# A change to a kernel

A Trainium2 kernel in Tile. Each change is traced through the code before it is run; then its result is given, and at the end why.

## The inputs

From the reference program:

~~~python
D_MODEL = 1024
BATCH = 1
SEQ = 2048
DEPTH = 1
HEAD_DIM = 64
N_HEADS_A = 8
N_KV_A = 2
N_HEADS_B = 8
N_KV_B = 2
WIDTH_A = N_HEADS_A * HEAD_DIM
WIDTH_B = N_HEADS_B * HEAD_DIM
MIX_WIDTH = WIDTH_A + WIDTH_B
Q_BLOCK = 128
WINDOW = 128
GRID_W = 64
ROPE_THETA = 10000.0
EPS = 1e-6
D_FF = ((8 * D_MODEL + 3 * 256 - 1) // (3 * 256)) * 256
IN_COLS = (N_HEADS_A + 2 * N_KV_A + N_HEADS_B + 2 * N_KV_B) * HEAD_DIM
SPLITS = tuple(int(s) for s in np.cumsum([WIDTH_A, N_KV_A * HEAD_DIM, N_KV_A * HEAD_DIM,
                                           WIDTH_B, N_KV_B * HEAD_DIM])[:])
kernel_name = "hybrid_axial_global_windowed_sink_gqa_encoder"
_drawn_inputs = setup_inputs
def setup_inputs(seed: int = 0) -> dict:
    key = jax.random.key(seed)
    ks = jax.random.split(key, 16)
    f32 = jnp.float32
    def gain(k, n):
        return 1.0 + 0.05 * jax.random.normal(k, (DEPTH, n), f32)
    def dense(k, fan_in, fan_out):
        return jax.random.normal(k, (DEPTH, fan_in, fan_out), f32) * fan_in ** -0.5
    return {
        "x": jax.random.normal(ks[0], (BATCH, SEQ, D_MODEL), f32),
        "norm_mix_pre": gain(ks[1], D_MODEL),
        "w_in": dense(ks[2], D_MODEL, IN_COLS),
        "q_norm_a": gain(ks[3], HEAD_DIM),
        "k_norm_a": gain(ks[4], HEAD_DIM),
        "sink_b": 0.5 * jax.random.normal(ks[5], (DEPTH, N_HEADS_B), f32),
        "group_norm_a": gain(ks[6], WIDTH_A),
        "group_norm_b": gain(ks[7], WIDTH_B),
        "w_out": dense(ks[8], MIX_WIDTH, D_MODEL),
        "norm_mix_post": gain(ks[9], D_MODEL),
        "norm_ffn_pre": gain(ks[10], D_MODEL),
        "w_gate": dense(ks[11], D_MODEL, D_FF),
        "w_up": dense(ks[12], D_MODEL, D_FF),
        "w_down": dense(ks[13], D_FF, D_MODEL),
        "norm_ffn_post": gain(ks[14], D_MODEL),
    }
def setup_inputs(seed=0):
    import zlib
    import numpy as np
    out = dict(_drawn_inputs(seed))
    spreads = {}
    factors = {'sink_b': 8.0}
    for name, (base, spread) in spreads.items():
        noise = np.random.default_rng([zlib.crc32(name.encode()), seed]).standard_normal(out[name].shape)
        drawn = base * np.exp(spread * noise) if base else spread * noise
        out[name] = __import__('jax').numpy.asarray(drawn.astype(out[name].dtype))
    for name, factor in factors.items():
        out[name] = (out[name] * factor).astype(out[name].dtype)
    return out
~~~

## The kernel

This version passes the check below. Parts that the changes do not touch are left out, as marked.

~~~python
from contextlib import ExitStack
import numpy as np
import concourse.bass as bass
import concourse.tile as tile
from concourse import mybir
from concourse.masks import make_identity
from concourse._compat import with_exitstack
F32 = mybir.dt.float32
F32R = mybir.dt.float32r
AF = mybir.ActivationFunctionType
ALU = mybir.AluOpType
AX = mybir.AxisListType
PSUM = bass.MemoryType.PSUM
DRAM = bass.MemoryType.DRAM
P = 128
S = 2048
D = 1024
NT = S // P
NK = D // P
HD = 64
DFF = 2816
NFF = DFF // P
CH = 512
NCH = S // CH
TPC = CH // P
EPS = 1e-6
SAFE_SCORE = 40.0
AHEAD = 3
LATE = 2
HP = 0
GAP = 400
LAG = AHEAD + LATE + 7
POOL_KT = tuple(k for k in range(NT) if k not in (7, 14, 15))
DVE_HI = ()
PREP_NS = 500
P1W = 18000
MX_NS = 200
TAILW = 18000
KV_NS = 3500
ES_ROW = 96
B0 = 432
BLAG = 2
PB = 2
GU_ORDER = (1, 6, 2, 7, 5, 4, 3)
FX_P = (1, 6)
W_BUFS = 5
WD_BUFS = 18
TAIL = 3
XR = 3
def f32(ap):
    return ap.bitcast(F32)
def r32(ap):
    return ap.bitcast(F32R)
ROWS = (slice(0, HD), slice(HD, P))
def mix(*streams):
    live = [[0.0, total, gen] for total, gen in streams]
    while live:
        s = min(live, key=lambda e: e[0] / e[1])
        try:
            s[0] += next(s[2])
        except StopIteration:
            live.remove(s)
def chain(*gens):
    for g in gens:
        yield from g
class Layer:
    def __init__(self, ctx, tc, ins, out):
# ... lines 68 to 71 left out
        dram = ctx.enter_context(tc.tile_pool(name="dram", bufs=1, space=DRAM))
        def scratch(name, shape, n):
            return [dram.tile(shape, F32, name=f"{name}{i}") for i in range(n)]
# ... lines 75 to 85 left out
        cp = ctx.enter_context(tc.tile_pool(name="const", bufs=1))
        self.sm = ctx.enter_context(tc.tile_pool(name="small", bufs=3))
        self.ident = cp.tile([P, P], F32, name="ident")
        make_identity(nc, self.ident)
        self.z1 = cp.tile([P, P], F32R, name="z1")
        nc.vector.memset(f32(self.z1)[:, 0:HD], 0.0)
        nc.vector.memset(f32(self.z1)[:, HD:P], 1.0)
        self.ones2 = cp.tile([P, 2], F32, name="ones2")
        nc.vector.memset(self.ones2, 1.0)
        self.mhalf = cp.tile([P, 16], F32, name="mhalf")
        nc.vector.memset(self.mhalf, -0.5)
        self.sink_b = cp.tile([P, 8], F32, name="sink_b")
        self.sink_c = cp.tile([8, 1], F32, name="sink_c")
        self.flag = cp.tile([1, 1], mybir.dt.int32, name="flag")
        self.gg = cp.tile([P, 8], F32, name="gg")
        self.gpre = cp.tile([P, NK], F32, name="gpre")
        self.gf = cp.tile([P, NK], F32, name="gf")
    def pool(self, name, bufs=1, side="left", psum=False):
        kw = {"space": PSUM} if psum else {}
        c = ExitStack()
        p = c.enter_context(self.tc.tile_pool(name=name, bufs=bufs, side=side, reuse_waits="tile", **kw))
        return p, c.close
    def load(self, dst, src, eng=None):
        (eng or self.nc.sync).dma_start(out=dst, in_=src)
    def bcast_row(self, dst, src):
        self.load(dst, src.partition_broadcast(P))
    def rsqrt(self, out, ssq, n, w):
        nc = self.nc
        ms = self.sm.tile([P, 16], F32, tag="ms", name="ms")
        nc.vector.tensor_scalar(ms[:, :w], ssq, 1.0 / n, EPS, op0=ALU.mult, op1=ALU.add)
        nc.gpsimd.tensor_tensor(out, ms[:, :w], self.mhalf[:, :w], op=ALU.pow)
    def bank(self, pool, tag, bufs=1):
        return pool.tile([P, 512], F32, tag=tag, bufs=bufs, name=tag)
    def mm_bank(self):
        return self.bank(self.ps, "mm", 3)
    def run(self):
        nc, tc = self.nc, self.tc
        self.ps, close_ps = self.pool("ps", psum=True)
        self.bp, close_b = self.pool("bp", 2)
        ps_p, close_pp = self.pool("ps_p", psum=True, side="right")
        self.ps_p = ps_p
        self.wp, close_wp = self.pool("wp", 2)
        self.wq, close_wq = self.pool("wq", 1, side="right")
        self.load(self.gpre, self.i["norm_mix_pre"].rearrange("(k p) -> p k", p=P))
        self.xts, self.pre, self.nat = {}, {}, {}
# ... lines 131 to 136 left out
        for g in (self.prep(0), self.prep(1)):
            for _ in g:
                pass
        mix((2 * 15552, self.proj((0, 1))), (24000, self.wait(20000, self.prep(2))))
        for t in range(2, NT):
            b = []
            last = t == NT - 1
            if t == 2:
                b += [self.heads(0), self.late_rope(1), self.heads(1)]
            else:
                if t >= 3 and not last:
                    b += [self.battn(t - 3), self.bfin(t - 3)]
                b += [self.heads(t - 1)]
            b += [self.prep(t + 1)] if t + 1 < NT else []
            if not last:
                b += [self.bmax(t - 2)]
            mix((15552, self.proj((t,))), (P1W, chain(*b)))
        close_wq()
        close_pp()
        close_kv = self.open_kv()
        self.load_kv(0)
        b = [self.battn(NT - 4), self.bfin(NT - 4), self.bmax(NT - 3), self.battn(NT - 3), self.bfin(NT - 3),
             self.heads(NT - 1)]
        for _ in chain(*b):
            pass
        close_wp()
        close_a = self.open_a(False)
        tail = chain(self.bmax(NT - 2), self.battn(NT - 2), self.bfin(NT - 2),
                     self.bmax(NT - 1), self.battn(NT - 1), self.bfin(NT - 1))
        mix((TAILW, tail), (36000, self.take(32 + LAG)), (36000, self.rest_kv()))
        close_b()
        self.rest(close_a, close_kv, close_ps)
        reg = nc.values_load(self.flag[0:1, 0:1], min_val=0, max_val=1)
        with tc.If(reg > 0):
            self.general()
    def general(self):
        self.ps, close_ps = self.pool("ps", psum=True)
        close_kv = self.open_kv()
        for q in range(NT // 4):
            self.load_kv(q)
        close_a = self.open_a(True)
        self.shifts()
        for _ in self.take(32 + LAG):
            pass
        self.rest(close_a, close_kv, close_ps)
    def open_a(self, general):
        self.shifted = general
        self.ap, close_a = self.pool("ap", 2, side="right")
        self.ps_a, self.close_pa = self.pool("ps_a", psum=True, side="right")
        self.stream = self.attn()
        self.unit = 0
        return close_a
    def rest(self, close_a, close_kv, close_ps):
        self.op, close_op = self.pool("op", 2)
        self.load_w_out()
        self.ffn_consts(self.op)
        early = {6 + (i * 8) // 8: i for i in range(8)}
        for t in range(1, NT):
            side = [self.outproj(t - 1)]
            if t in early:
                side.append(self.ffn_prep(early[t], lambda: self.op.tile([P, D], F32, tag="xr", bufs=XR, name="xr"),
                                          lambda: self.bank(self.ps_a, "ow")))
            mix((33000, self.take(32 * t + 32 + LAG)), (11300 + 9 * GAP + 8 * PREP_NS * (len(side) - 1), chain(*side)))
        for _ in self.take(1 << 30):
            pass
        close_a()
        close_kv()
        close_ps()
        self.wg = self.i["w_gate"].rearrange("(k p) n -> p k n", p=P)
        self.wu = self.i["w_up"].rearrange("(k p) n -> p k n", p=P)
        self.fx, close_fx = self.pool("fx", side="right")
        self.ps_g, close_g = self.pool("ps_g", psum=True)
        self.ngu = 0
        for _ in self.outproj(NT - 1):
            pass
        close_op()
        self.close_pa()
        self.fl, close_fl = self.pool("fl")
        self.ps_h, close_h = self.pool("ps_h", psum=True, side="right")
        self.ffn_consts(self.fl)
        NJ = NFF // 2
        for c in range(2):
            X = {}
            def sweep(c=c, X=X):
                for j in range(NJ):
                    yield from self.gate_up(c, j, X, j == 0)
            if c == 0:
                prep = chain(*(self.ffn_prep(t, self.st, self.gu_bank) for t in range(8, NT)))
                mix((NJ * 56 * 648, sweep()), (8 * 9 * PREP_NS, self.wait(3000, prep)))
            else:
                for _ in sweep():
                    pass
        close_fl()
        close_fx()
        self.fd, close_fd = self.pool("fd", side="right")
        self.gfp = self.fd.tile([P, D], F32, tag="gfp", bufs=1, name="gfp")
        self.bcast_row(self.gfp, self.i["norm_ffn_post"])
        self.down()
        close_fd()
        close_h()
        close_g()
    def wait(self, ns, gen):
        yield ns
        yield from gen
    def small_consts(self):
        nc = self.nc
        gains = self.sm.tile([1, 2, HD], F32, tag="gains", bufs=1, name="gains")
        big = self.sm.tile([1, 4], F32, tag="big", bufs=1, name="big")
# ... lines 245 to 258 left out
    def b_consts(self):
        nc, bp = self.nc, self.bp
        self.G = self.wp.tile([P, 2, 2, HD], F32, tag="G", bufs=1, name="G")
# ... lines 262 to 266 left out
        self.band = bp.tile([P, 3 * P], F32, tag="band", bufs=1, name="band")
# ... lines 268 to 272 left out
        self.VB = [bp.tile([P, 2, 2, P], F32R, tag=f"VB{r}", bufs=1, name=f"VB{r}") for r in range(self.NR)]
        self.K2B = [bp.tile([HD + 1, 2, P], F32R, tag=f"K2B{r}", bufs=1, name=f"K2B{r}") for r in range(self.NR)]
# ... lines 275 to 278 left out
        self.va = [self.wp.tile([P, 2, 192], F32R, tag=f"va{r}", bufs=1, name=f"va{r}") for r in range(1)]
        self.K2A = [self.wp.tile([HD + 1, 2, P], F32R, tag=f"K2A{r}", bufs=1, name=f"K2A{r}") for r in range(1)]
# ... lines 281 to 284 left out
    def load_w_in(self, k0, k1):
        nc, wp = self.nc, self.wp
        w_in = self.i["w_in"].rearrange("(k p) n -> p k n", p=P)
        if k0 == 0:
            self.w_hi = self.wq.tile([P, NK, 1536], F32R, tag="w_hi", bufs=1, name="w_hi")
            self.w_lo = self.wq.tile([P, NK, 1536], F32R, tag="w_lo", bufs=1, name="w_lo")
        for k in range(k0, k1):
            for n in range(3):
                raw = self.bp.tile([P, 512], F32, tag=("pf", "ph", "pl")[n], bufs=(2, PB, PB)[n], name="wraw")
                if n < 2:
# ... lines 295 to 297 left out
                    srcs = [raw[:, g * 256:(g + 1) * 256].rearrange("p (q d) -> p q d", d=HD) for g in range(2)]
                else:
                    self.load(raw.rearrange("p (a c) -> p a c", a=2),
                              w_in[:, k].rearrange("p (a c) -> p a c", a=2)[:, :, 512:768])
# ... lines 302 to 307 left out
    def load_x(self, t):
        if t < NT and t not in self.xts:
            if t == 1:
                x_t = self.wp.tile([P, 2, 640], F32, tag="nat", bufs=1, name="x_t")
                x_t = x_t.rearrange("p a b -> p (a b)")[:, 0:D]
            else:
                x_t = self.wp.tile([P, D], F32, tag="x", bufs=1, name="x_t")
            self.load(x_t, self.i["x"][t * P:(t + 1) * P, :])
            self.xts[t] = x_t
    def prep(self, t):
# ... lines 318 to 320 left out
        tab = wp.tile([P, 4, HD], F32, tag="tab", name="tab")
        self.load(tab, self.i["rope"][t * P:(t + 1) * P])
        hl = []
        for h in range(2):
            tp = self.bank(self.ps, "oo", 2) if t == 2 else self.mm_bank()
            for k in range(4):
                nc.tensor.transpose(out=tp[:, k * P:(k + 1) * P],
                                    in_=x_t[:, (h * 4 + k) * P:(h * 4 + k + 1) * P], identity=self.ident)
            xh = wp.tile([P, 4, P], F32R, tag="xh", bufs=4, name="xh")
            xl = wp.tile([P, 4, P], F32R, tag="xl", bufs=4, name="xl")
# ... lines 331 to 335 left out
        ssq = sm.tile([P, 1], F32, tag="ssq", name="ssq")
        nc.scalar.activation(x_t, x_t, AF.Square, accum_out=ssq)
        rstd = sm.tile([P, 2], F32, tag="rstd", name="rstd")
        self.rsqrt(rstd[:, 0:1], ssq, D, 1)
        nc.vector.tensor_scalar(rstd[:, 1:2], rstd[:, 0:1], 0.125, None, op0=ALU.mult)
        TA = wp.tile([P, 2, 2, HD], F32, tag="TA", bufs=2, name="TA")
# ... lines 342 to 344 left out
    def proj(self, tiles):
        nc = self.nc
        pq = {}
        for j, t in enumerate(tiles):
            pq[t] = [self.bank(self.ps_p, "pp", 3) if j == 0 else self.mm_bank() for _ in range(3)]
        for k in range(NK):
            for j, (wn, first, last) in enumerate(((0, True, False), (1, False, False), (0, False, True))):
                w = (self.w_hi, self.w_lo)[wn]
                for t in tiles:
                    lhs = self.pre[t][0][k // 4][j // 2][:, k % 4, :]
                    for n in range(3):
                        nc.tensor.matmul(pq[t][n], lhsT=lhs, rhs=w[:, k, n * 512:(n + 1) * 512],
                                         start=(k == 0 and first), stop=(k == NK - 1 and last))
                    yield 648
        for j, t in enumerate(tiles):
            self.evac(t, pq[t])
            if j == 0:
                self.rope(t)
    def evac(self, t, pq):
        nc = self.nc
        rstd = self.pre[t][1]
        nat = self.wp.tile([P, 2, 640], F32, tag="nat", bufs=1, name="nat")
        kv = pq[2].rearrange("p (a b) -> p a b", a=2)
# ... lines 368 to 378 left out
    def late_rope(self, t):
        self.rope(t)
        return
        yield
    def rope(self, t):
# ... lines 384 to 388 left out
        sq = wp.tile([P, 640], F32, tag="rs", bufs=1, name="sq")
        nc.scalar.activation(sq, a, AF.Square)
        ss = sm.tile([P, 10], F32, tag="ss", name="ss")
        nc.vector.tensor_reduce(ss, sq.rearrange("p (h d) -> p h d", d=HD), axis=AX.X, op=ALU.add)
        f = sm.tile([P, 10], F32, tag="f", name="f")
        self.rsqrt(f, ss, HD, 10)
        res = []
        for grp in (1, 0):
# ... lines 397 to 399 left out
            rc = wp.tile([P, 640], F32, tag=f"rc{grp}", bufs=1, name="rc")
            rs = wp.tile([P, 640], F32, tag="rs", bufs=1, name="rs")
            rc3 = rc.rearrange("p (h d) -> p h d", d=HD)
            rs3 = rs.rearrange("p (h d) -> p h d", d=HD)
            if grp == 0:
                parts = ((slice(0, 8), TA[:, 0, 0, :], TA[:, 0, 1, :]), (slice(8, 10), TA[:, 1, 0, :], TA[:, 1, 1, :]))
            else:
                parts = ((slice(0, 10), tab[:, 2, :], tab[:, 3, :]),)
            for hs, C, Sn in parts:
# ... lines 409 to 412 left out
                nc.vector.tensor_tensor(rs3[:, hs, 32:64], src[:, hs, 0:32],
                                        Sn[:, 32:64].unsqueeze(1).broadcast_to([P, n, 32]), op=ALU.mult)
            nc.vector.tensor_tensor(rc, rc, rs, op=ALU.add)
            res.append(rc3)
        self.roped = res[::-1]
    def heads(self, t):
        nc, wp, bp = self.nc, self.wp, self.bp
        ra, rb = self.roped
        RA = wp.tile([P, 2, 512], F32R, tag="RA", bufs=1, name="RA")
        RB = bp.tile([P, 2, 512], F32R, tag="RB", bufs=3, name="RB")
        tk = self.mm_bank()[:, 0:2 * P].rearrange("p (a c) -> p a c", a=2)
        for j, src in ((1, rb), (0, ra)):
            nc.tensor.transpose(out=tk[:, j, :], in_=src[:, 8:10, :].rearrange("p h d -> p (h d)"),
                                identity=self.ident)
        K1A = wp.tile([P, 2, P], F32R, tag="K1A", bufs=1, name="K1A")
        K2A = self.K2A[0]
        k2b = self.K2B[t % self.NR]
        dst = []
        for s in ((t - 4) // 4, t // 4, (t + 4) // 4):
            pos = t - (4 * s - 1)
            if 0 <= s < NT // 4 and 0 <= pos < 6:
                if s not in self.K1B:
                    self.K1B[s] = bp.tile([P, 2, 6 * P], F32R, tag="K1B", bufs=2, name="K1B")
                dst.append(self.K1B[s][:, :, pos * P:(pos + 1) * P])
        for g in range(2):
            for h in range(2):
                for d in dst:
                    nc.scalar.activation(d[ROWS[h], g, :], tk[ROWS[g], 1, :], AF.Copy)
                nc.scalar.activation(K1A[ROWS[h], g, :], tk[ROWS[g], 0, :], AF.Copy)
            nc.vector.tensor_tensor(k2b[0:HD, g, :], tk[ROWS[g], 1, :], f32(dst[0])[ROWS[g], g, :], op=ALU.subtract)
            nc.vector.tensor_tensor(K2A[0:HD, g, :], tk[ROWS[g], 0, :], f32(K1A)[ROWS[g], g, :], op=ALU.subtract)
        self.load(self.K1D[t // 4][t % 4], f32(K1A))
        self.load(self.K2D[t // 4][t % 4], f32(K2A))
        yield 218
        for src, R in ((rb, RB), (ra, RA)):
            tp = self.mm_bank()
            for p in range(4):
                nc.tensor.transpose(out=tp[:, p * P:(p + 1) * P],
                                    in_=src[:, 2 * p:2 * p + 2, :].rearrange("p h d -> p (h d)"), identity=self.ident)
            for g in range(2):
                nc.scalar.activation(R[ROWS[g], g, :], tp[ROWS[g]], AF.Copy)
                nc.vector.tensor_tensor(R[ROWS[1 - g], g, :], tp[ROWS[g]], f32(R)[ROWS[g], g, :], op=ALU.subtract)
            yield 436
        self.load(self.QA[t], f32(RA))
        self.RB[t] = RB
    def kwin(self, t, kb):
        pos = kb - (4 * (t // 4) - 1)
        return self.K1B[t // 4][:, :, pos * P:(pos + 1) * P]
    def bmax(self, t):
        nc, bp, sm = self.nc, self.bp, self.sm
        RB = self.RB[t]
        R2 = bp.tile([ES_ROW + 2, 2, 512], F32R, tag="R2B", bufs=1, name="R2B")
        for g in range(2):
            self.load(f32(R2)[0:HD, g, :], f32(RB)[ROWS[g], g, :])
        self.R2B[t] = R2
        lo = 1 if t == 0 else 0
        hi = 2 if t == NT - 1 else 3
        n = (hi - lo) * P
        s0 = (t % 4 + lo) * P
        seg = self.K1B[t // 4]
        mx = sm.tile([P, 8], F32, tag="mx", name="mx")
        for h in range(8):
            g, p = h // 4, h % 4
            sc = self.mm_bank()
            nc.tensor.matmul(sc[:, 0:n], lhsT=RB[:, g, p * P:(p + 1) * P], rhs=seg[:, g, s0:s0 + n],
                             start=True, stop=True)
            nc.vector.tensor_tensor_reduce(out=sc[:, 0:n], in0=sc[:, 0:n], in1=self.band[:, lo * P:hi * P],
                                           op0=ALU.add, op1=ALU.max, scale=1.0, scalar=-3.0e38,
                                           accum_out=mx[:, h:h + 1])
            yield 163
        nc.vector.tensor_tensor(mx, mx, self.sink_b, op=ALU.max)
        yield MX_NS
        tp = self.mm_bank()
        nc.tensor.transpose(out=tp[0:8, 0:P], in_=mx, identity=self.ident)
        mr = bp.tile([8, P], F32R, tag="mr", bufs=1, name="mr")
        nc.scalar.activation(mr, tp[0:8, 0:P], AF.Copy, scale=-1.0)
        es = bp.tile([8, P], F32, tag="es", bufs=1, name="es")
        nc.scalar.activation(es, f32(mr), AF.Exp, bias=self.sink_c)
        eh = bp.tile([8, 2, P], F32R, tag="eh", bufs=1, name="eh")
        nc.scalar.activation(eh[:, 0, :], es, AF.Copy)
        nc.vector.tensor_tensor(eh[:, 1, :], es, f32(eh)[:, 0, :], op=ALU.subtract)
        self.load(f32(R2)[HD:HD + 1].rearrange("o g (p c) -> o (g p) c", p=4), f32(mr))
        for j in range(2):
            self.load(f32(R2)[ES_ROW + j:ES_ROW + j + 1].rearrange("o g (p c) -> o (g p) c", p=4), f32(eh)[:, j, :])
        yield 109
    def battn(self, t):
        nc, bp = self.nc, self.bp
        RB, R2 = self.RB.pop(t), self.R2B.pop(t)
        kbs = [kb for kb in (t - 1, t, t + 1) if 0 <= kb < NT]
        units = [(g, kb) for g in range(2) for kb in kbs]
        oT = bp.tile([P, 512], F32, tag="oT", bufs=1, name="oT")
        den = bp.tile([P, 512], F32, tag="den", bufs=1, name="den")
        pend, O = {}, {}
        for u in range(len(units) + BLAG):
            if u < len(units):
                g, kb = units[u]
                sc = self.mm_bank()
                nc.tensor.matmul(sc, lhsT=self.kwin(t, kb)[:, g, :], rhs=RB[:, g, :], start=True, stop=False)
                nc.tensor.matmul(sc, lhsT=self.K2B[kb % self.NR][:, g, :], rhs=R2[0:HD + 1, g, :], start=False, stop=True)
                pf = bp.tile([P, 512], F32, tag="pf", bufs=2, name="pf")
                nc.scalar.activation(pf, sc, AF.Exp)
                if kb != t:
                    sg = 1 if kb > t else -1
                    pv = pf.rearrange("p (h c) -> p h c", h=4)
                    nc.gpsimd.affine_select(out=pv, in_=pv, pattern=[[0, 4], [sg, P]], compare_op=ALU.is_ge,
                                            fill=0.0, base=0, channel_multiplier=-sg)
                ph = bp.tile([P, 512], F32R, tag="ph", bufs=PB, name="ph")
                pl = bp.tile([P, 512], F32R, tag="pl", bufs=PB, name="pl")
                nc.scalar.activation(ph, pf, AF.Copy)
                nc.vector.tensor_tensor(pl, pf, f32(ph), op=ALU.subtract)
                pend[u] = ph, pl
                yield 432 if u >= BLAG else B0
            if u >= BLAG:
                g, kb = units[u - BLAG]
                ph, pl = pend.pop(u - BLAG)
                f, l = kb == kbs[0], kb == kbs[-1]
                if f:
                    O[g] = self.bank(self.ps, "oo", 2)
                V = self.VB[kb % self.NR]
                nc.tensor.matmul(O[g], lhsT=V[:, g, 0, :], rhs=ph, start=f, stop=False)
                nc.tensor.matmul(O[g], lhsT=V[:, g, 1, :], rhs=ph, start=False, stop=False)
                nc.tensor.matmul(O[g], lhsT=V[:, g, 0, :], rhs=pl, start=False, stop=False)
                if l:
                    nc.tensor.matmul(O[g], lhsT=self.z1[ES_ROW:ES_ROW + 2, :], rhs=R2[ES_ROW:ES_ROW + 2, g, :],
                                     start=False, stop=True)
                    nc.scalar.activation(den[ROWS[g]], O[g][HD:P], AF.Copy)
                    nc.scalar.activation(oT[ROWS[g]], O[g][0:HD], AF.Copy)
                yield 648
        self.bend = oT, den
    def bfin(self, t):
        oT, den = self.bend
        for j in range(4):
            self.normalize(oT, den, j)
            yield 200
        self.load(self.OB[t], oT)
    def open_kv(self):
        self.kv, close_kv = self.pool("kv", 2, side="right")
        ap = self.kv
        self.K1 = ap.tile([P, NT, 2, P], F32R, tag="K1", bufs=1, name="K1")
        self.K2 = ap.tile([HD + 1, NT, 2, P], F32R, tag="K2", bufs=1, name="K2")
        self.V = ap.tile([P, NT, 2, 192], F32R, tag="V", bufs=1, name="V")
        self.qt, self.fin = {}, {}
        self.nxy, self.ns = 0, 0
        self.load_q(0)
        return close_kv
    def load_kv(self, q):
        ts = slice(4 * q, 4 * q + 4)
        self.load(f32(self.K1)[:, ts], self.K1D[q].rearrange("t p g c -> p t g c"))
        self.load(f32(self.K2)[:, ts], self.K2D[q].rearrange("t p g c -> p t g c"))
        self.load(f32(self.V)[:, ts], self.VD[q].rearrange("t p g c -> p t g c"))
    def rest_kv(self):
        for q in range(1, NT // 4):
            self.load_kv(q)
            yield KV_NS
    def shifts(self):
        nc, ap, sm = self.nc, self.ap, self.sm
        for t in range(NT):
            RA = [ap.tile([P, 512], F32R, tag="pha", bufs=6, name="RAs") for g in range(2)]
            for g in range(2):
                self.load(f32(RA[g]), self.QA[t][:, g, :])
            mx = sm.tile([P, 8, 4], F32, tag="mx4", name="mx4")
            for h in range(8):
                g, p = h // 4, h % 4
                for q in range(4):
                    sc = self.mm_bank()
                    nc.tensor.matmul(sc.rearrange("p (t c) -> p t c", t=4), lhsT=RA[g][:, p * P:(p + 1) * P],
                                     rhs=self.K1[:, 4 * q:4 * q + 4, g, :], start=True, stop=True)
                    nc.vector.tensor_reduce(mx[:, h, q:q + 1], sc, axis=AX.X, op=ALU.max)
            m1 = sm.tile([P, 8], F32, tag="mx", name="m1")
            nc.vector.tensor_reduce(m1, mx, axis=AX.X, op=ALU.max)
            tp = self.mm_bank()
            nc.tensor.transpose(out=tp[0:8, 0:P], in_=m1, identity=self.ident)
            mr = sm.tile([8, P], F32R, tag="mrs", bufs=1, name="mrs")
            nc.scalar.activation(mr, tp[0:8, 0:P], AF.Copy, scale=-1.0)
            self.load(self.SH[t], f32(mr))
        self.load_shift(0)
    def load_q(self, t):
        if t >= NT or t in self.qt:
            return
        R1 = self.kv.tile([P, 2, 512], F32R, tag="R1", name="R1")
        R2 = self.kv.tile([HD + 1, 2, 512], F32R, tag="R2", name="R2")
        self.load(f32(R1), self.QA[t])
        for g in range(2):
            self.load(f32(R2)[0:HD, g, :], self.QA[t][ROWS[g], g, :])
        self.qt[t] = R1, R2
        if t > 0 and self.shifted:
            self.load_shift(t)
    def load_shift(self, t):
        self.load(f32(self.qt[t][1])[HD:HD + 1].rearrange("o g (p c) -> o (g p) c", p=4),
                  self.SH[t].rearrange("(o h) c -> o h c", o=1))
    def s_bank(self, t):
        if t == 0:
            return self.mm_bank()
        self.ns += 1
        return self.bank(self.ps_a, "a1") if self.ns % 4 == 0 else self.mm_bank()
    def xy_banks(self, t):
        if t == 0:
            return [self.bank(self.ps_a, "a1"), self.bank(self.ps_a, "a2")]
        r = []
        for _ in range(2):
            r.append(self.bank(self.ps_a, "a2") if self.nxy % 3 == 2 else self.bank(self.ps, "oo", 2))
            self.nxy += 1
        return r
    def take(self, stop):
        while self.unit < stop:
            try:
                with self.tc.high_priority(offset=HP):
                    c = next(self.stream)
            except StopIteration:
                return
            yield c
    def normalize(self, o, den, j):
        cs = slice(j * P, (j + 1) * P)
        self.nc.vector.reciprocal(den[:, cs], den[:, cs])
        self.nc.vector.tensor_tensor(o[:, cs], o[:, cs], den[:, cs], op=ALU.mult)
    def attn(self):
        nc, ap = self.nc, self.ap
        units = [(t, g, kt) for t in range(NT) for g in range(2) for kt in range(NT)]
        pend, acc, XY, out, later, norm = {}, {}, {}, {}, {}, {}
        for u in range(len(units) + AHEAD + LATE + 6):
            self.unit = u
            if u < len(units):
                t, g, kt = units[u]
                if g == 0 and kt == 8:
                    self.qt.pop(t - 1, None)
                    self.load_q(t + 1)
                R1, R2 = self.qt[t]
                sc = self.s_bank(t)
                nc.tensor.matmul(sc, lhsT=self.K1[:, kt, g, :], rhs=R1[:, g, :], start=True, stop=False)
                n = HD + 1 if self.shifted else HD
                nc.tensor.matmul(sc, lhsT=self.K2[0:n, kt, g, :], rhs=R2[0:n, g, :], start=False, stop=True)
                nc.scalar.activation(sc, sc, AF.Exp)
                ph = ap.tile([P, 512], F32R, tag="pha", bufs=6, name="pha")
                pl = ap.tile([P, 512], F32R, tag="pla", bufs=4, name="pla")
                if kt in DVE_HI:
                    nc.vector.tensor_copy(ph, sc)
                else:
                    nc.scalar.activation(ph, sc, AF.Copy)
                nc.vector.tensor_tensor(pl, sc, f32(ph), op=ALU.subtract)
                if kt in POOL_KT:
                    a = acc.get((t, g))
                    if a is None:
                        acc[t, g] = ph
                    elif a.dtype == F32R:
                        acc[t, g] = ap.tile([P, 512], F32, tag="acc", name="acc")
                        nc.gpsimd.tensor_tensor(acc[t, g], f32(a), f32(ph), op=ALU.add)
                    else:
                        nc.gpsimd.tensor_tensor(a, a, f32(ph), op=ALU.add)
                pend[u] = ph, pl
                yield 432
            if 0 <= u - AHEAD < len(units):
                t, g, kt = units[u - AHEAD]
                ph, pl = pend.pop(u - AHEAD)
                f, l = kt == 0, kt == NT - 1
                if f:
                    XY[t, g] = self.xy_banks(t)
                X, Y = XY[t, g]
                nc.tensor.matmul(X, lhsT=self.V[:, kt, g, 0:P], rhs=ph, start=f, stop=l)
                nc.tensor.matmul(Y, lhsT=self.V[:, kt, g, HD:192], rhs=pl, start=f, stop=False)
                if kt not in POOL_KT:
                    nc.tensor.matmul(Y, lhsT=self.z1, rhs=ph, start=False, stop=False)
                if l:
                    if g == 0:
                        out[t] = (ap.tile([P, 512], F32, tag="oa", bufs=2, name="oa"),
                                  ap.tile([P, 512], F32, tag="dena", bufs=1, name="dena"))
                    oa = out[t][0]
                    nc.scalar.activation(oa[ROWS[g]], X[HD:P], AF.Copy)
                    nc.vector.tensor_tensor(oa[ROWS[g]], X[0:HD], oa[ROWS[g]], op=ALU.add)
                    later[u + LATE] = t, g
                yield 432
            if u in later:
                t, g = later.pop(u)
                oa, den = out[t]
                X, Y = XY.pop((t, g))
                a = acc.pop((t, g))
                ah = ap.tile([P, 512], F32R, tag="aha", bufs=1, name="aha")
                al = ap.tile([P, 512], F32R, tag="ala", bufs=1, name="ala")
                nc.scalar.activation(ah, a, AF.Copy)
                nc.vector.tensor_tensor(al, a, f32(ah), op=ALU.subtract)
                nc.tensor.matmul(Y, lhsT=self.z1, rhs=ah, start=False, stop=False)
                nc.tensor.matmul(Y, lhsT=self.z1, rhs=al, start=False, stop=True)
                nc.scalar.activation(den[ROWS[g]], Y[HD:P], AF.Copy)
                nc.vector.tensor_tensor(oa[ROWS[g]], Y[0:HD], oa[ROWS[g]], op=ALU.add)
                if g == 1:
                    norm[u + 1] = t, oa, den, 0
                yield 432
            if u in norm:
                t, oa, den, j = norm.pop(u)
                self.normalize(oa, den, j)
                if j < 3:
                    norm[u + 1] = t, oa, den, j + 1
                else:
                    self.fin[t] = oa
    def load_w_out(self):
        nc, op = self.nc, self.op
        self.wo_hi = op.tile([P, 8, D], F32R, tag="wo_hi", bufs=1, name="wo_hi")
        self.wo_lo = op.tile([P, 8, D], F32R, tag="wo_lo", bufs=1, name="wo_lo")
        for j in range(8):
            raw = op.tile([P, D], F32, tag="xr", bufs=XR, name="woraw")
            for h in range(2):
                r0 = 512 * (j // 4) + 256 * h + HD * (j % 4)
                self.load(raw[ROWS[h]], self.i["w_out"][r0:r0 + HD])
            nc.scalar.activation(self.wo_hi[:, j], raw, AF.Copy, scale=self.gg[:, j:j + 1])
            nc.vector.scalar_tensor_tensor(self.wo_lo[:, j], raw, self.gg[:, j:j + 1], f32(self.wo_hi[:, j]),
                                           op0=ALU.mult, op1=ALU.subtract)
    def outproj(self, t):
        nc, op, sm = self.nc, self.op, self.sm
        ob = op.tile([P, 512], F32, tag="ob", bufs=1, name="ob")
        self.load(ob, self.OB[t])
        gs = self.bank(self.ps_a, "ow")
        hl = []
        for j, o in ((1, ob), (0, self.fin.pop(t))):
            h_ = op.tile([P, 512], F32R, tag="oh", name="oh")
            l_ = op.tile([P, 512], F32R, tag="ol", name="ol")
# ... lines 727 to 730 left out
            sq = op.tile([P, 512], F32, tag="sqo", bufs=1, name="sqo")
            nc.scalar.activation(sq, o, AF.Square)
            yield GAP
            rd = op.tile([P, P], F32, tag="rd", bufs=1, name="rd")
            nc.vector.tensor_reduce(rd, sq.rearrange("p (h c) -> p c h", h=4), axis=AX.X, op=ALU.add)
            nc.tensor.matmul(gs[:, 2 * j:2 * j + 2], lhsT=rd, rhs=self.ones2, start=True, stop=True)
            hl.append((h_, l_))
            yield 430
        hl = hl[::-1]
        rg = sm.tile([P, 4], F32, tag="rg", name="rg")
        self.rsqrt(rg, gs[:, 0:4], 512, 4)
        mix_ = op.tile([P, D], F32, tag="mix", bufs=1, name="mix")
        for n in range(2):
            cs = slice(n * 512, (n + 1) * 512)
            for j in range(2):
                h_, l_ = hl[j]
                ps = self.bank(self.ps_a, "ow")
                for p in range(4):
                    pc = slice(p * P, (p + 1) * P)
                    k = 4 * j + p
                    nc.tensor.matmul(ps, lhsT=h_[:, pc], rhs=self.wo_hi[:, k, cs], start=(p == 0), stop=False)
                    yield 216
                    nc.tensor.matmul(ps, lhsT=h_[:, pc], rhs=self.wo_lo[:, k, cs], start=False, stop=False)
                    yield 216
                    nc.tensor.matmul(ps, lhsT=l_[:, pc], rhs=self.wo_hi[:, k, cs], start=False, stop=(p == 3))
                    yield 216
                if j == 0:
                    nc.scalar.activation(mix_[:, cs], ps, AF.Copy, scale=rg[:, 0:1])
                else:
                    nc.vector.scalar_tensor_tensor(mix_[:, cs], ps, rg[:, 2:3], mix_[:, cs],
                                                   op0=ALU.mult, op1=ALU.add)
                yield GAP
        self.load(self.MX[t], mix_)
    def ffn_consts(self, pool):
        self.gpost = pool.tile([P, D], F32, tag="gpost", bufs=1, name="gpost")
        self.bcast_row(self.gpost, self.i["norm_mix_post"])
    def ffn_prep(self, t, tile, bank):
# ... lines 768 to 774 left out
        s2 = sm.tile([P, 2], F32, tag="s2", name="s2")
        r2 = sm.tile([P, 2], F32, tag="r2", name="r2")
# ... lines 777 to 780 left out
        yield PREP_NS
        nc.vector.tensor_tensor(x_t, x_t, m_t, op=ALU.add)
        self.load(self.X2[t], x_t)
        yield PREP_NS
# ... lines 785 to 790 left out
        for s in range(2):
            tp = bank()
            for k in range(4):
                nc.tensor.transpose(out=tp[:, k * P:(k + 1) * P],
# ... lines 795 to 798 left out
        if not late:
            self.load(self.XA[c][q], xv)
            return
        self.load(self.XB[c][q][:, 0], xv[:, 1])
        xo = tile()
        ov = xo.rearrange("p (s k c) -> p s k c", s=2, k=4)
        self.load(ov, self.XA[c][q])
        T = nc.gpsimd.tensor_tensor
# ... lines 807 to 814 left out
    X_SRC = {1: (0, 0), 2: (0, 1), 3: (1, 0), 7: (1, 1), 6: (1, 2), 5: (1, 3), 4: (1, 4)}
    def x_combo(self, c, p):
        nc = self.nc
        pool = self.fx if p in FX_P else self.fl
        xh = pool.tile([P, 4, CH], F32R, tag=f"xh{p}", bufs=1, name=f"xh{p}")
        xl = pool.tile([P, 4, CH], F32R, tag=f"xl{p}", bufs=1, name=f"xl{p}")
        b, s = self.X_SRC[p]
        for h in range(2):
# ... lines 823 to 828 left out
            for q in range(2):
                nc.scalar.activation(hi[:, q], st[:, q], AF.Copy)
                nc.vector.tensor_tensor(lo[:, q], st[:, q], f32(hi[:, q]), op=ALU.subtract)
        return xh, xl
    def st(self):
        return self.fl.tile([P, D], F32, tag="st", bufs=4, name="st")
    def w_load(self, w, j):
        nc, fx = self.nc, self.fx
        raw = fx.tile([P, NK, 2 * P], F32, tag="wraw", bufs=2, name="wraw")
        self.load(raw, w[:, :, 2 * P * j:2 * P * (j + 1)])
        A = {(r, s): raw[:, 4 * s:4 * s + 4, r * P:(r + 1) * P] for r in (0, 1) for s in (0, 1)}
        S = {i: fx.tile([P, 4, P], F32, tag=f"s{i}", bufs=1, name=f"s{i}") for i in range(1, 5)}
        self.sums(nc.gpsimd, S, A[0, 0], A[0, 1], A[1, 0], A[1, 1])
        return {1: A[0, 0], 2: A[0, 1], 3: S[4], 4: A[1, 1], 5: S[1], 6: S[2], 7: S[3]}
    def sums(self, eng, S, a11, a12, a21, a22):
        eng.tensor_tensor(S[1], a21, a22, op=ALU.add)
        eng.tensor_tensor(S[2], S[1], a11, op=ALU.subtract)
        eng.tensor_tensor(S[3], a11, a21, op=ALU.subtract)
        eng.tensor_tensor(S[4], a12, S[2], op=ALU.subtract)
    def gate_up(self, c, j, X, fresh):
        nc, fx = self.nc, self.fx
        gate = {}
        for u, w in enumerate((self.wg, self.wu)):
            ops = self.w_load(w, j)
            o = {}
            def sb(name, bufs):
                return fx.tile([P, CH], F32, tag=f"{name}{u}", bufs=bufs, name=name)
            def done(key, src):
                if u == 0:
                    nc.scalar.activation(o[key], src, AF.Silu)
                    gate[key] = o[key]
                else:
                    eng = nc.vector if key in ("11", "12") else nc.gpsimd
                    eng.tensor_tensor(gate[key], gate[key], src, op=ALU.mult)
            for p in GU_ORDER:
# ... lines 864 to 866 left out
                wh = fx.tile([P, 4, P], F32R, tag="wh", bufs=W_BUFS, name="wh")
                wl = fx.tile([P, 4, P], F32R, tag="wl", bufs=W_BUFS, name="wl")
# ... lines 869 to 899 left out
        S = dict(zip((1, 2, 3, 4), (o["11"], o["12"], o["21"], o["22"])))
# ... lines 901 to 903 left out
    def gu_bank(self):
        self.ngu += 1
        return self.bank(self.ps_g, "gu", 5) if self.ngu % 8 < 5 else self.bank(self.ps_h, "gv", 3)
    NJ = NFF // 2
    B_SRC = {1: (0, 0), 2: (1, 0), 3: (1, 1)}
    def wd_quarter(self, j, r, n):
        st = self.fd.tile([P, CH], F32, tag="wdr", bufs=4, name="wdr")
        f = 2 * j + r
        self.load(st, self.i["w_down"][f * P:(f + 1) * P, n * CH:(n + 1) * CH])
        return st
    def wd_combo(self, p, j):
# ... lines 915 to 917 left out
        elif p == 5:
            src = self.T[j] = fd.tile([P, CH], F32, tag=f"T{j}", bufs=1, name=f"T{j}")
# ... lines 920 to 929 left out
        wh = fd.tile([P, CH], F32R, tag="wdh", bufs=WD_BUFS, name="wdh")
        wl = fd.tile([P, CH], F32R, tag="wdl", bufs=WD_BUFS, name="wdl")
# ... lines 932 to 934 left out
    def a_combo(self, p, c, j):
        nc, fd = self.nc, self.fd
        st = fd.tile([P, CH], F32, tag="ar", bufs=3, name="ar")
        self.load(st, self.AC[c][j][:, p - 1])
        ah = fd.tile([P, CH], F32R, tag="ah", bufs=4, name="ah")
        al = fd.tile([P, CH], F32R, tag="al", bufs=4, name="al")
        nc.scalar.activation(ah, st, AF.Copy)
        nc.vector.tensor_tensor(al, st, f32(ah), op=ALU.subtract)
        return ah, al
    def down_product(self, p, c, W, last=False):
        nc = self.nc
        acc = [self.gu_bank() for _ in range(4)]
# ... lines 947 to 962 left out
    def down(self):
        nc, fd = self.nc, self.fd
        self.T, W = {}, {}
        C = [[fd.tile([P, 4, CH], F32, tag=f"C{c}{i}", bufs=1, name=f"C{c}{i}") for i in range(4)] for c in range(2)]
        V = nc.vector.tensor_tensor
        for p in (1, 5, 6, 7, 4):
# ... lines 969 to 985 left out
            W = {}
# ... lines 987 to 993 left out
        W = {}
# ... lines 995 to 1000 left out
    def finish(self, t, y0, y1):
        nc, fd, sm = self.nc, self.fd, self.sm
        x_t = fd.tile([P, D], F32, tag="x2", bufs=2, name="x2f")
        self.load(x_t, self.X2[t])
        sq = sm.tile([P, 2], F32, tag="fsq", name="fsq")
        s1 = sm.tile([P, 1], F32, tag="fs1", name="fs1")
        r = sm.tile([P, 1], F32, tag="fr", name="fr")
        for n, y in enumerate((y0, y1)):
            junk = fd.tile([P, CH], F32, tag="junk", bufs=1, name="junkf")
# ... lines 1010 to 1018 left out
def encoder_layer(ctx: ExitStack, tc: tile.TileContext, ins, out):
    Layer(ctx, tc, ins, out).run()
_INS = ["x", "norm_mix_pre", "w_in", "q_norm_a", "k_norm_a", "sink_b", "group_norm_a", "group_norm_b", "w_out",
        "norm_mix_post", "norm_ffn_pre", "w_gate", "w_up", "w_down", "norm_ffn_post"]
def rope_tables():
    rows = S // 64
    row = np.repeat(np.arange(rows, dtype=np.float32), 64)
    col = np.tile(np.arange(64, dtype=np.float32), rows)
# ... lines 1027 to 1036 left out
def kernel(**inputs):
# ... lines 1038 to 1045 left out
    for name in _INS + ["rope"]:
        a = arrays[f"in_{name}_dram"]
        args[name] = nc.dram_tensor(f"in_{name}_dram", a.shape, mybir.dt.from_np(a.dtype), kind="ExternalInput").ap()
    out = nc.dram_tensor("out_0_dram", (S, D), F32, kind="ExternalOutput").ap()
# ... lines 1050 to 1054 left out
~~~

## The check

Each version is built for the chip and then run in the instruction-level simulator with its race detector on. The run must end, and the outputs must be finite and agree with the reference within bounds. A version can fail by a data race, a semaphore race, a deadlock, NaN or inf, wrong values, a read of memory that it has not written, or a refusal by the build. The simulator fills memory that was never written with NaN and refuses most reads of bytes that still belong to an earlier tile. Tile gives a tile its slot at its first write; tiles of one tag take their slots in the order in which the code first writes them, while other ready work may be reordered; a deadlock over slots is found when the kernel is built. The race detector takes semaphore waits and drains, with what follows from them, as order. Queue order serves between TensorE's matmuls and transposes, except in the row-tile case below; on another engine it does not order a compute instruction's write after an earlier compute instruction's read, whatever the distance. It also counts as data races, when nothing orders them, two engines on one PSUM bank and 32-partition quadrant, reads included; two matmuls from different row tiles of one tiling mode into one bank and quadrant; and two Pool instructions in which different Q7 cores both read or both write the same 16 partitions, the cores being counted from each operand's start partition. A wait on an engine's compute instruction covers its earlier compute instructions. Most reads of SBUF or PSUM bytes last written under another tensor's name are refused, padding included.

## Change 1, to the kernel above

~~~diff
--- before.py
+++ after.py
@@ -36,6 +36,8 @@
 P1W = 18000
 MX_NS = 200
 TAILW = 18000
+EARLY = 11
+EARLY_NS = 3000
 KV_NS = 3500
 ES_ROW = 96
 B0 = 432
@@ -153,17 +155,17 @@
             mix((15552, self.proj((t,))), (P1W, chain(*b)))
         close_wq()
         close_pp()
-        close_kv = self.open_kv()
+        close_kv = self.open_kv(False)
         self.load_kv(0)
-        b = [self.battn(NT - 4), self.bfin(NT - 4), self.bmax(NT - 3), self.battn(NT - 3), self.bfin(NT - 3),
-             self.heads(NT - 1)]
-        for _ in chain(*b):
-            pass
+        b = chain(self.battn(NT - 4), self.bfin(NT - 4), self.bmax(NT - 3), self.battn(NT - 3),
+                  self.heads(NT - 1), self.bfin(NT - 3))
+        mix((24000, b), (24000, self.wait(EARLY_NS, self.take(EARLY))))
+        self.load_kv(NT // 4 - 1)
         close_wp()
-        close_a = self.open_a(False)
+        self.ap, close_a = self.pool("ap", 2, side="right")
         tail = chain(self.bmax(NT - 2), self.battn(NT - 2), self.bfin(NT - 2),
                      self.bmax(NT - 1), self.battn(NT - 1), self.bfin(NT - 1))
-        mix((TAILW, tail), (36000, self.take(32 + LAG)), (36000, self.rest_kv()))
+        mix((TAILW, tail), (36000, self.take(32 + LAG)))
         close_b()
         self.rest(close_a, close_kv, close_ps)
         reg = nc.values_load(self.flag[0:1, 0:1], min_val=0, max_val=1)
@@ -171,21 +173,14 @@
             self.general()
     def general(self):
         self.ps, close_ps = self.pool("ps", psum=True)
-        close_kv = self.open_kv()
+        close_kv = self.open_kv(True)
         for q in range(NT // 4):
             self.load_kv(q)
-        close_a = self.open_a(True)
+        self.ap, close_a = self.pool("ap", 2, side="right")
         self.shifts()
         for _ in self.take(32 + LAG):
             pass
         self.rest(close_a, close_kv, close_ps)
-    def open_a(self, general):
-        self.shifted = general
-        self.ap, close_a = self.pool("ap", 2, side="right")
-        self.ps_a, self.close_pa = self.pool("ps_a", psum=True, side="right")
-        self.stream = self.attn()
-        self.unit = 0
-        return close_a
     def rest(self, close_a, close_kv, close_ps):
         self.op, close_op = self.pool("op", 2)
         self.load_w_out()
@@ -545,7 +540,11 @@
             self.normalize(oT, den, j)
             yield 200
         self.load(self.OB[t], oT)
-    def open_kv(self):
+    def open_kv(self, general):
+        self.shifted = general
+        self.ps_a, self.close_pa = self.pool("ps_a", psum=True, side="right")
+        self.stream = self.attn()
+        self.unit = 0
         self.kv, close_kv = self.pool("kv", 2, side="right")
         ap = self.kv
         self.K1 = ap.tile([P, NT, 2, P], F32R, tag="K1", bufs=1, name="K1")
@@ -553,21 +552,21 @@
         self.V = ap.tile([P, NT, 2, 192], F32R, tag="V", bufs=1, name="V")
         self.qt, self.fin = {}, {}
         self.nxy, self.ns = 0, 0
+        self.kv_done = set()
         self.load_q(0)
         return close_kv
     def load_kv(self, q):
+        if q in self.kv_done:
+            return
+        self.kv_done.add(q)
         ts = slice(4 * q, 4 * q + 4)
         self.load(f32(self.K1)[:, ts], self.K1D[q].rearrange("t p g c -> p t g c"))
         self.load(f32(self.K2)[:, ts], self.K2D[q].rearrange("t p g c -> p t g c"))
         self.load(f32(self.V)[:, ts], self.VD[q].rearrange("t p g c -> p t g c"))
-    def rest_kv(self):
-        for q in range(1, NT // 4):
-            self.load_kv(q)
-            yield KV_NS
     def shifts(self):
         nc, ap, sm = self.nc, self.ap, self.sm
         for t in range(NT):
-            RA = [ap.tile([P, 512], F32R, tag="pha", bufs=6, name="RAs") for g in range(2)]
+            RA = [self.kv.tile([P, 512], F32R, tag="pha", bufs=6, name="RAs") for g in range(2)]
             for g in range(2):
                 self.load(f32(RA[g]), self.QA[t][:, g, :])
             mx = sm.tile([P, 8, 4], F32, tag="mx4", name="mx4")
@@ -601,9 +600,9 @@
         self.load(f32(self.qt[t][1])[HD:HD + 1].rearrange("o g (p c) -> o (g p) c", p=4),
                   self.SH[t].rearrange("(o h) c -> o h c", o=1))
     def s_bank(self, t):
+        self.ns += 1
         if t == 0:
-            return self.mm_bank()
-        self.ns += 1
+            return self.bank(self.ps_a, "ow") if self.ns % 2 == 0 else self.mm_bank()
         return self.bank(self.ps_a, "a1") if self.ns % 4 == 0 else self.mm_bank()
     def xy_banks(self, t):
         if t == 0:
@@ -626,7 +625,7 @@
         self.nc.vector.reciprocal(den[:, cs], den[:, cs])
         self.nc.vector.tensor_tensor(o[:, cs], o[:, cs], den[:, cs], op=ALU.mult)
     def attn(self):
-        nc, ap = self.nc, self.ap
+        nc = self.nc
         units = [(t, g, kt) for t in range(NT) for g in range(2) for kt in range(NT)]
         pend, acc, XY, out, later, norm = {}, {}, {}, {}, {}, {}
         for u in range(len(units) + AHEAD + LATE + 6):
@@ -636,14 +635,17 @@
                 if g == 0 and kt == 8:
                     self.qt.pop(t - 1, None)
                     self.load_q(t + 1)
+                if t == g == 0 and kt % 4 == 0 and kt < 8:
+                    self.load_kv(kt // 4)
+                    self.load_kv(kt // 4 + 1)
                 R1, R2 = self.qt[t]
                 sc = self.s_bank(t)
                 nc.tensor.matmul(sc, lhsT=self.K1[:, kt, g, :], rhs=R1[:, g, :], start=True, stop=False)
                 n = HD + 1 if self.shifted else HD
                 nc.tensor.matmul(sc, lhsT=self.K2[0:n, kt, g, :], rhs=R2[0:n, g, :], start=False, stop=True)
                 nc.scalar.activation(sc, sc, AF.Exp)
-                ph = ap.tile([P, 512], F32R, tag="pha", bufs=6, name="pha")
-                pl = ap.tile([P, 512], F32R, tag="pla", bufs=4, name="pla")
+                ph = self.kv.tile([P, 512], F32R, tag="pha", bufs=6, name="pha")
+                pl = self.kv.tile([P, 512], F32R, tag="pla", bufs=4, name="pla")
                 if kt in DVE_HI:
                     nc.vector.tensor_copy(ph, sc)
                 else:
@@ -654,7 +656,7 @@
                     if a is None:
                         acc[t, g] = ph
                     elif a.dtype == F32R:
-                        acc[t, g] = ap.tile([P, 512], F32, tag="acc", name="acc")
+                        acc[t, g] = self.kv.tile([P, 512], F32, tag="acc", name="acc")
                         nc.gpsimd.tensor_tensor(acc[t, g], f32(a), f32(ph), op=ALU.add)
                     else:
                         nc.gpsimd.tensor_tensor(a, a, f32(ph), op=ALU.add)
@@ -673,8 +675,8 @@
                     nc.tensor.matmul(Y, lhsT=self.z1, rhs=ph, start=False, stop=False)
                 if l:
                     if g == 0:
-                        out[t] = (ap.tile([P, 512], F32, tag="oa", bufs=2, name="oa"),
-                                  ap.tile([P, 512], F32, tag="dena", bufs=1, name="dena"))
+                        out[t] = (self.ap.tile([P, 512], F32, tag="oa", bufs=2, name="oa"),
+                                  self.ap.tile([P, 512], F32, tag="dena", bufs=1, name="dena"))
                     oa = out[t][0]
                     nc.scalar.activation(oa[ROWS[g]], X[HD:P], AF.Copy)
                     nc.vector.tensor_tensor(oa[ROWS[g]], X[0:HD], oa[ROWS[g]], op=ALU.add)
@@ -685,8 +687,8 @@
                 oa, den = out[t]
                 X, Y = XY.pop((t, g))
                 a = acc.pop((t, g))
-                ah = ap.tile([P, 512], F32R, tag="aha", bufs=1, name="aha")
-                al = ap.tile([P, 512], F32R, tag="ala", bufs=1, name="ala")
+                ah = self.ap.tile([P, 512], F32R, tag="aha", bufs=1, name="aha")
+                al = self.ap.tile([P, 512], F32R, tag="ala", bufs=1, name="ala")
                 nc.scalar.activation(ah, a, AF.Copy)
                 nc.vector.tensor_tensor(al, a, f32(ah), op=ALU.subtract)
                 nc.tensor.matmul(Y, lhsT=self.z1, rhs=ah, start=False, stop=False)
~~~

### Trace

1. Hunks in order.
- Constants: `EARLY = 11` and `EARLY_NS = 3000` are added.
- `run`: `open_kv(False)`. The serial block before `close_wp` becomes a mix with `take(EARLY)`, `heads(NT - 1)` moves ahead of `bfin(NT - 3)`, and `load_kv(3)` follows the mix. The `ap` pool opens inline, and `rest_kv` is dropped.
- `general`: `open_kv(True)`, with `ap` opened inline.
- `open_a` is removed; its flag, `ps_a`, stream and unit move into `open_kv`.
- `load_kv` gains the `kv_done` guard; `rest_kv` is removed.
- `shifts`: the `RAs` tiles come from `kv`, tag `pha`.
- `s_bank`: t = 0 alternates `ow` with `mm`, and `ns` counts there too.
- `attn`: `pha`, `pla` and `acc` come from `kv`; `oa`, `dena`, `aha` and `ala` from `self.ap`; quarters are loaded at kt 0 and 4 of (0, 0).

2. How far does the early take run? `while self.unit < stop` is tested before each `next`. Units 0 to 2 give one yield each; from u = 3 there are two. With `unit` at 10 after the PV yield, one more `next` sets `self.unit = 11` and yields the score part of kt = 11. The loop then stops. The largest key tile touched is 11, which lies in quarter 2.

3. Who fills those quarters before the first read? `load_kv(0)` stands in `run`. At kt = 0 the guard skips 0 and loads 1; at kt = 4 it skips 1 and loads 2, ahead of the matmul with kt = 4. Kt 8 to 11 read quarter 2, written to DRAM by `heads(8)` to `heads(11)`, all traced in earlier loop trips. Quarter 3 needs `heads(15)`. That generator is in `b`, the mix runs until both streams stop, and only then comes `self.load_kv(NT // 4 - 1)`. The first reader of quarter 3 is u = 12, in the second take. The V stores sit in lines left out, but they belong to `proj`/`evac`/`rope`, which ends before this block. Could a read of quarter 3 precede its load? The position of the `load_kv` line rules it out.

4. Query tiles: `load_q(0)` is in `open_kv`, after `self.shifted = general` and `self.qt` are set. At u = 8 `load_q(1)` writes the second `R1`/`R2` buffers (pool bufs 2). `QA[0]` and `QA[1]` were stored long before. With `shifted` False, `n = HD`, so R2 row 64 is not read. In the general run `load_q(0)` skips the shift, `shifts` ends with `load_shift(0)`, and `take` starts afterwards, so row 64 is written before use.

5. SBUF while `wp` and `bp` still live. `kv` now holds per partition: K1 16·2·128·4 = 16384; K2 16384; V 16·2·192·4 = 24576; R1 2·4096 = 8192; R2 8192; pha 6·2048 = 12288; pla 8192; acc 2·2048 = 4096. The sum is 98304. The closed `wq` held `w_hi` and `w_lo`, 8·1536·4 = 49152 each, also 98304. So beside the same left-hand pools the requirement equals what already fitted. Later `ap` holds oa 4096, dena 2048, aha 2048, ala 2048 = 10240, and kv + ap is unchanged from before: the 24576 bytes only moved. Space is not exceeded.

6. Is `self.ap` needed before it exists? The first use is `l` at u − 3 = 15, so u = 18, in the second take. `ap` opens after the first mix. The generator no longer binds `ap` at its start, and `self.ap` is looked up at use. In `shifts` the name `ap` is still bound and RA uses `self.kv`, so that is sound.

7. PSUM. `ps` has mm 3 + oo 2 = 5 banks, `ps_a` has a1, a2, ow = 3, total 8. `ps_a` opens after `close_pp()`, which frees pp's 3. The right-hand stack has only `ps_a` until `close_pa` in `rest`. In `general` it opens after the first `rest` closed everything, so the counts agree.

8. Could slots form a cycle now that `mm` is shared with battn, bmax and heads? Each attn score is written, exponentiated and read for ph and pl before its yield. battn's `sc`, bmax's `sc` and `tp`, and heads' `tk` and `tp` are likewise consumed before their next yield. No `mm` tile is kept across a switch. `ow` at t = 0 is the same kind of tile, and outproj's `ow` users start only in `rest`, after `take(44)` has passed u = 31. No circle through `mm` or `ow`.

9. a1/a2 with one buffer: Y of (0, 0) is still written at u = 20, while Y of (0, 1) is first written at u = 19. Does that lock? The u = 20 work needs acc of g = 0, ah, al and old Y, none of which depends on the new Y; the waiting matmul can be passed over by this ready work. The diff does not alter that shape, and acc, pha and pla keep their buffer numbers. At the early stop, pha 6 to 11 fill six slots. pl 11 takes pl 7's slot, whose PV was traced at u = 10. No early unit waits on second-take work.

10. Does an early unit wait on something after `heads(15)`? Its kv slots wait on `wq` tiles, read by `proj(15)`, already traced. `ap` tiles wait on `wp` tiles, whose last readers are in `heads(15)` and its stores. Those need `mm` slots from units that depend on quarters 0 to 2 only, so the chain ends.

11. Reordered `heads(15)` before `bfin(13)`: `self.bend` holds oT and den of battn(13), and heads does not touch those tags. K2B slot 15 % NR was rewritten after battn(13) before too, and still is. `close_wp` comes after the mix, so K1A, K2A and RA are in an open pool. Nothing is lost there.

12. Counters: `ns` reaches 32 over t = 0, and 32 % 4 = 0, so later a1 picks keep their phase. `open_kv` resets `nxy`, `ns`, `unit`, `kv_done` and `stream` for `general`, whose four `load_kv` calls therefore really load, and attn's calls return early. Guard closed.

13. New race chances: Pool now runs attn's `acc` adds beside battn's `affine_select`. All start at partition 0, so a core keeps its own 16 partitions. The Trainium skill's PSUM page says two engines on one bank and quadrant collide, but the mixed streams hold separate bank tiles, and a bank passes on only after its readers are done. Matmuls on `z1[ES_ROW...]` go to `oo` only, while early attn accumulates in a1 and a2, so row tiles of the two streams do not meet in a bank.

14. Weighing: the riskiest access is the read of K1/K2/V by early units while `heads(15)` is outstanding. It closes on stop 11 with kt ≤ 11 and on `load_kv(3)` after the mix. Space ties exactly with the freed `wq`. The residue is the slot order in the scheduler. The forecast is a pass.

Verdict before the run: it passes the check (chance of passing: 86 in 100).

### Result

The version passed the check.

## Why change 1 passed

A near version read memory that it had not written, or went out of bounds:

~~~text
RuntimeError: Attempt to read data for sbuf tensor K1_4910 (id: 710) accessed memory that's potentially conflicting with
  - w_hi_231 (line 284, id: 18)
~~~

From that version to this one:

~~~diff
--- before.py
+++ after.py
@@ -37,5 +37,5 @@
 MX_NS = 200
 TAILW = 18000
-EARLY = 12
+EARLY = 11
 EARLY_NS = 3000
 KV_NS = 3500
~~~

The place most easily broken is the early take, which runs while only K/V quarters 0 to 2 are loaded. `attn` loads at kt 0 and 4 only (`kt % 4 == 0 and kt < 8`). Quarter 3 comes from `self.load_kv(NT // 4 - 1)`, after the mix that contains `heads(NT - 1)`.

`take` tests `self.unit < stop` before each `next`, and `attn` sets `self.unit = u` when a new unit begins. With `EARLY = 11` the last `next` starts from unit 10, sets 11 and yields after the score of kt 11. That is the last tile of quarter 2.

With `EARLY = 12` unit 11 still satisfies the test. One `next` yields the value products of u = 11; the following one sets unit 12 and issues the score matmul on `self.K1[:, 12, 0, :]` before any load of quarter 3 has been traced.

The near version's message names `K1_4910` over bytes of `w_hi_231`, a tile of the closed `wq` pool in which `kv` now lies. It does not name the key tile; kt 12 is the likely one, being the first outside the loaded quarters. The deciding rule, that most reads of bytes still belonging to an earlier tile are refused, is in the check, and this refusal is in the message; the overshoot by one unit is in the code.

On a chip. No chip run of this version is shown, and a pass in the simulator leaves that open.

The trace in hindsight. The forecast was right. Steps 2 and 3 decided it: stop 11 ends on the score of kt 11, and quarter 3 is loaded before u = 12. The near version's failure confirms that reading of the bound.

Step 13 is false in "Pool now runs attn's `acc` adds beside battn's `affine_select`" as a new risk: the earlier kernel's tail mix already ran `battn(NT - 2)` and `battn(NT - 1)` beside `take(32 + LAG)`. Step 8 has the same slip in "now that `mm` is shared with battn, bmax and heads": that tail mix already shared `mm` between attn and both `bmax` and `battn`, so only `heads` is new.

The recounts hold: 98304 bytes for `kv` and for `wq`, 24576 moved, 10240 for `ap`, eight banks, 32 counts in `s_bank`. Step 3 rested on left-out lines for the V stores, and step 11 for `NR`. The pass settles the slot-order doubt of step 14 for this build.

To carry over. When a generator is run early up to a bound tested before each `next`, work out the last unit it actually begins, and check that every operand of that unit's first instruction has been loaded earlier in the code.
